# A change to a kernel

A Trainium2 kernel in raw Bass. Each change is traced through the code before it is run; then its result is given, and at the end why.

## The inputs

From the reference program:

~~~python
D_MODEL = 1024
BATCH = 1
SEQ = 256
DEPTH = 2
CHUNK = 64
EPS = 1e-6
ROPE_BASE = 10000.0
RET_HEADS = 4
RET_DIM = 128
RET_VDIM = 128
ATT_HEADS = 8
ATT_DIM = 64
ATT_LEFT_CHUNKS = 8
REL_CLIP = 128
REL_SIZE = CHUNK - 1 + REL_CLIP + 1
SB_HEADS = 16
SB_DIM = 64
SB_BLOCK = 128
N_EXPERTS = 16
N_GROUPS = 4
TOP_K = 2
D_EXPERT = 512
N_EVEN = (DEPTH + 1) // 2
N_ODD = DEPTH // 2
RET_W = RET_HEADS * RET_DIM
RET_VW = RET_HEADS * RET_VDIM
ATT_W = ATT_HEADS * ATT_DIM
EVEN_IN = 2 * RET_W + 2 * RET_VW + 3 * ATT_W
EVEN_MIX = RET_VW + ATT_W
EVEN_SPLITS = (RET_W, 2 * RET_W, 2 * RET_W + RET_VW, 2 * RET_W + 2 * RET_VW,
               2 * RET_W + 2 * RET_VW + ATT_W, 2 * RET_W + 2 * RET_VW + 2 * ATT_W)
SB_W = SB_HEADS * SB_DIM
ODD_IN = 3 * SB_W
HEAD_DIM = 64
N_A_LAYERS = DEPTH // 2
N_B_LAYERS = DEPTH - N_A_LAYERS
MEM_LEN = 256
MEM_HEADS = 4
MEM_W = MEM_HEADS * HEAD_DIM
RWKV_HEADS = (D_MODEL - MEM_W) // HEAD_DIM
RWKV_W = RWKV_HEADS * HEAD_DIM
BLOCK = 128
def setup_inputs(seed=0):
    out = dict(first_inputs(seed))
    for name, value in second_inputs(seed + 1).items():
        if name != "x":
            out[name + "_2"] = value
    return out
def setup_inputs(seed=0):
    import zlib
    import numpy as np
    out = dict(_drawn_inputs(seed))
    spreads = {}
    factors = {'att_q_norm_g': 8.0,
     'att_k_norm_g': 3.64,
     'ffn_pre_norm_2': 4.765,
     'mix_norm_2': 3.517,
     'ffn_post_norm_2': 5.769,
     'mem_norm_2': 8.0,
     'mem_q_norm_2': 8.0,
     'mem_k_norm_2': 8.0,
     'a_w_up_2': 5.368,
     'a_a0_2': 3.176,
     'a_kk_scale_2': 64.0,
     'a_k_a_2': 6.016,
     'a_lnx_g_2': 52.633,
     'a_lnx_b_2': 64.0,
     'b_q_norm_2': 8.0,
     'kv_norm_2': 22.355,
     'kv_k_norm_2': 21.697,
     'rel_bias_2': 17.36}
    for name, (base, spread) in spreads.items():
        noise = np.random.default_rng([zlib.crc32(name.encode()), seed]).standard_normal(out[name].shape)
        drawn = base * np.exp(spread * noise) if base else spread * noise
        out[name] = __import__('jax').numpy.asarray(drawn.astype(out[name].dtype))
    for name, factor in factors.items():
        out[name] = (out[name] * factor).astype(out[name].dtype)
    return out
~~~

## The kernel

This version passes the check below. Parts that the changes do not touch are left out, as marked.

~~~python
from contextlib import ExitStack
import math
import numpy as np
import concourse.bass as bass
from concourse import mybir
F32 = mybir.dt.float32
F32R = mybir.dt.float32r
BF16 = mybir.dt.bfloat16
U32 = mybir.dt.uint32
ALU = mybir.AluOpType
ACT = mybir.ActivationFunctionType
AX = mybir.AxisListType
P = 128
T = 256
NT = T // P
D = 1024
KD = D // P
# ... lines 18 to 20 left out
RAW = 3
PIECE = 2048
# ... lines 23 to 83 left out
class Plan:
    def __init__(self):
        self.pieces = []
        self.held = [None] * RAW
        self.loads = [0] * RAW
        self.slot = 0
        self.ada_order = []
# ... lines 91 to 97 stand in the diff
        self.pieces.append(dict(kind=kind, what=what, slot=s, after=[self.held[s]], landed=16 * self.loads[s]))
        self.held[s] = free
        self.slot = (s + 1) % RAW
    def rwkv(self):
        self.pieces.append(dict(kind="rwkv", what=0, slot=0, after=[self.held[0], self.held[1]], landed=0))
        self.held[0] = self.held[1] = ("rwkv_over", 1)
        self.slot = 2
    def ada(self, row, third):
# ... lines 106 to 127 stand in the diff
        order.append(("down", n - 1))
        for kind, c in order:
            self.split += 1
            self.add(kind, (name, c), ("w_lo", self.split))
        self.swi_chunks += n
def plan():
# ... lines 134 to 149 left out
    p.swiglu("pre1", FFN_CHUNKS)
    p.gemm("mem1", 512)
    p.gemm("b_q", D)
    p.gemm("b_out", D, 512)
    p.swiglu("post1", FFN_CHUNKS)
# ... lines 155 to 160 stand in the diff
         "n_mem1", "n_mix1", "n_post1"]
JOB_BASE = {"att": 0, "mem0": 16, "mem1": 24, "dil": 32}
def build(nc, a, out):
    ctx = ExitStack()
    with ctx:
# ... lines 166 to 168 left out
        def sem(name):
            if name not in sems:
                sems[name] = ctx.enter_context(nc.semaphore(name))
            return sems[name]
        scratch_bias = nc.dram_tensor("bias_rows", [20, 512], F32, kind="Internal").ap()
        ring = sb("ring", [P, RAW * PIECE])
        w_hi = sb("w_hi", [P, RAW, PIECE], F32R)
        w_lo = sb("w_lo", [P, RAW, PIECE], F32R)
        h_hi = sb("h_hi", [P, KD, T], F32R)
        h_lo = sb("h_lo", [P, KD, T], F32R)
# ... lines 179 to 195 left out
        def bank(b, n=1):
            return psum[:, b, :] if n == 1 else psum[:, b:b + n, :].rearrange("p b n -> p (b n)")
# ... lines 198 to 207 left out
        for nm, w in (("ident", 128), ("ones", 128), ("neg_from", 128), ("neg_ones", 128), ("chunk_incl", 128),
                      ("head_ones", 128), ("head_cols", 2), ("lower", 16)):
# ... lines 210 to 212 left out
        hT = view(HT, KD, T)
# ... lines 214 to 217 left out
        def piece(n):
            s = PL.pieces[n]["slot"]
            return ring[:, s * PIECE:(s + 1) * PIECE]
# ... lines 221 to 243 left out
        NSHIFT = {"n_even": mcols[:, 0, 0, :], "n_moe0": mcols[:, 0, 2, :], "n_odd": mcols[:, 1, 0, :],
# ... lines 245 to 334 left out
        JOBS = {"att": [("att", h, t) for h in range(8) for t in range(NT)],
# ... lines 336 to 338 left out
        def gemm_dst(name, c):
            lo = 512 * c
# ... lines 341 to 380 left out
        def _(sp):
# ... lines 382 to 391 left out
            def load(n, src, k):
                s = PL.pieces[n]["slot"]
                sp.dma_start(piece(n).rearrange("p (k n) -> p k n", k=k), src).then_inc(sem(f"landed{s}"), 16)
            def static_piece(n):
                pc = PL.pieces[n]
# ... lines 397 to 424 left out
            def ada_half(t, h, before):
                src = ada_1[:, t, h, :]
                sp.wait_ge(sem("ada_used"), ADA_PIECES + before)
                sp.dma_start(ada1, src).then_inc(sem("ada1_landed"), 16)
            def moe(name):
                s = PL.swi[name]
                layer, first = int(name[-1]), s["first"]
# ... lines 432 to 437 left out
                with sp.Fori(0, loops - 1) as i:
                    for q in range(4):
                        r = 2 + 3 * q
                        for j, (kind, e, half) in enumerate((("gate", 2 * i + 2 + (q + 1) // 2, (q + 1) % 2),
# ... lines 442 to 444 left out
                            sp.wait_ge(sem("w_lo"), s["split"] + 12 * i + 12 + r + j - 2)
# ... lines 446 to 472 left out
        def _(pl):
            pl.dma_start(cact[:, :], a["c"].rearrange("a (p t) -> p (a t)", t=KD)).then_inc(sem("c_in"), 16)
            pl.dma_start(x[:, :, :], a["x"].rearrange("a (t p) d -> p (a t) d", p=P)).then_inc(sem("x_in"), 16)
            pl.dma_start(keep[:, :], a["c_keep"]).then_inc(sem("keep_in"), 16)
            pl.dma_start(gcols[:, :, :], a["gain_cols"].rearrange("p (n k) -> p n k", k=KD)).then_inc(sem("cols_in"), 16)
# ... lines 478 to 495 left out
            pl.dma_start(view(WORK, 2176), a["c_even"]).then_inc(sem("even_in"), 16)
# ... lines 497 to 500 left out
            def toeplitz(dst, row, t):
# ... lines 502 to 508 stand in the diff
                    toeplitz(bias_att(h, t), h, t).then_inc(sem("bias_in"), 16)
            pl.dma_start(anti, a["c_anti"]).then_inc(sem("anti_in"), 16)
            pl.wait_ge(sem("bias_in"), 256)
            pl.wait_ge(sem("even_in"), 16)
# ... lines 513 to 523 left out
            pl.wait_ge(sem("norm_T"), 4 * (NORMS.index("n_mix0") + 1))
            pl.wait_ge(sem("heads_ok"), 3)
            pl.dma_start(rw_reset, a["c_reset"]).then_inc(sem("reset_in"), 16)
            pl.wait_ge(sem("x_new"), 7)
# ... lines 528 to 534 stand in the diff
                        toeplitz(bias_dil(g, h, t), 8 + 4 * g + h, t).then_inc(sem("bias2_in"), 16)
# ... lines 536 to 538 left out
        def blocks_tok(src, tiles, dst):
# ... lines 540 to 562 left out
        TR_BASE, n = {}, 0
        for nm, bl in TRS.items():
            TR_BASE[nm] = n
            n += len(bl)
        def tr_counts(nm):
            e = TR_BASE[nm] + len(TRS[nm])
# ... lines 569 to 576 stand in the diff
                for i, (srcs, _) in enumerate(TRS[nm]):
                    B = TR_BASE[nm] + i
                    e = B - 4
                    if e >= 0:
                        pe.wait_ge(sem("tr_act" if e % 2 == 0 else "tr_dve"), e // 2 + 1)
# ... lines 582 to 584 left out
            def transposed(nm):
                na, nd = tr_counts(nm)
                if na > 0:
                    pe.wait_ge(sem("tr_act"), na)
                if nd > 0:
                    pe.wait_ge(sem("tr_dve"), nd)
            def norm(nm):
# ... lines 592 to 600 left out
                pe.wait_ge(sem("norm_act"), 4 * (n + 1))
# ... lines 602 to 607 stand in the diff
                    if G >= 4:
                        for e in EVAC[G - 4]:
                            pe.wait_ge(sem(e[0]), e[1])
# ... lines 611 to 631 stand in the diff
                def zero_products(start):
# ... lines 633 to 635 left out
                        m.then_inc(sem("sums_done"), 1)
# ... lines 637 to 643 stand in the diff
                            pe.matmul(o, wh[:, k, fs], h_hi[:, k, :], start=k == 0, stop=False)
                            pe.matmul(o, wh[:, k, fs], h_lo[:, k, :], start=False, stop=False)
                            m = pe.matmul(o, wl[:, k, fs], h_hi[:, k, :], start=False, stop=k == KD - 1)
                    m.then_inc(sem("w_used"), 1)
# ... lines 648 to 654 stand in the diff
                            ts = slice(P * t, P * t + P)
                            for h in range(2):
                                o, hs = bank(2 * t + h), slice(512 * h, 512 * h + 512)
                                for lhs, rhs in ((hh, wh), (hh, wl), (hl, wh)):
                                    m = pe.matmul(o, lhs[:, f, ts], rhs[:, f, hs], start=False, stop=False,
                                                  skip_group_check=True)
                    m.then_inc(sem("w_used"), 1)
# ... lines 662 to 668 stand in the diff
                with pe.Fori(0, loops) as i:
# ... lines 670 to 680 left out
            def attention(kind, *ready):
                for r in ready:
                    pe.wait_ge(sem(r[0]), r[1])
                jobs, base = JOBS[kind], JOB_BASE[kind]
# ... lines 685 to 742 left out
            pe.wait_ge(sem("ada_used"), KD)
# ... lines 744 to 906 left out
            for g in range(3):
# ... lines 908 to 920 left out
                for l in range(5):
# ... lines 922 to 928 left out
                    for s in range(2):
# ... lines 930 to 932 left out
                        for m4 in range(4):
                            cols = slice(P * m4, P * m4 + P)
# ... lines 935 to 948 left out
            for c in range(4):
# ... lines 950 to 968 left out
                for i in range(6):
                    cols = slice(P * i, P * i + P)
# ... lines 971 to 976 left out
            for i in range(7):
# ... lines 978 to 988 left out
                if i >= 1:
# ... lines 990 to 993 left out
                    pair = slice(P * i1, P * i1 + P)
# ... lines 995 to 1024 left out
        def _(act):
# ... lines 1026 to 1030 left out
            def norm(nm):
# ... lines 1032 to 1047 left out
                for j in (0, 1, 4, 5):
                    b = j // 2
                    act.wait_ge(sem("norm_T"), 4 * n + b + 1)
                    shift = NSHIFT[nm][:, j:j + 1] if nm in NSHIFT else 0.0
                    act.activation(hT[:, j, :], bank(b)[:, T * (j % 2):T * (j % 2) + T], ACT.Identity, bias=shift,
# ... lines 1053 to 1064 stand in the diff
                        act.activation(d, ps[:, 0:d.shape[1]], ACT.Copy).then_inc(sem("ev_act"), 1)
                    elif kind == "feat":
                        act.activation(flat(dst[:, 0:2, :]), ps, ACT.Copy,
                                       scale=0.125 if c < 2 else 1.0).then_inc(sem("ev_act"), 1)
                    elif kind == "kv":
# ... lines 1070 to 1076 stand in the diff
                                act.wait_ge(sem("shift_mixed"), n - 3)
# ... lines 1078 to 1083 stand in the diff
                    if B % 2 == 0:
                        act.wait_ge(sem("tr_done"), B + 1)
                        act.activation(dst, bank(4 + B % 4)[:, 0:P * len(srcs)], ACT.Copy).then_inc(sem("tr_act"), 1)
            def heads(n):
# ... lines 1088 to 1109 stand in the diff
                s = PL.swi[nm]
                G0, U0 = s["base"], s["split"]
                def chunk(c, q, n, split):
                    act.wait_ge(sem("w_used"), U0 + n + 1)
                    act.wait_ge(sem("hid_ready"), max(G0 + c, 1) if isinstance(c, int) else G0 + c)
                    act.activation(flat(hid[q % 2]), bank(4 + 2 * (q % 2)), ACT.Silu).then_inc(sem("silu_done"), 1)
# ... lines 1116 to 1121 stand in the diff
                with act.Fori(0, loops) as i:
                    for q in range(4):
                        chunk(4 * i + q + 1, q + 1, 12 * i + 3 * q + 2,
                              lambda j: split_piece(nm, 3 * q + 2 + j, 12 * i + 3 * q + 2 + j, i))
# ... lines 1126 to 1128 left out
            def attention(kind):
                jobs, base = JOBS[kind], JOB_BASE[kind]
                for j in range(len(jobs) + 1):
                    J = base + j
                    if j < len(jobs):
# ... lines 1134 to 1139 left out
                        dst = att_p[:, j % 2, :].rearrange("p (s n) -> p s n", n=T)[:, 0:len(segs), 0:n]
# ... lines 1141 to 1154 left out
            def modulation(layer):
# ... lines 1156 to 1162 stand in the diff
            act.activation(proj_e[:, :, 1536:2048], proj_e[:, :, 1536:2048], ACT.Silu).then_inc(sem("even_gate"), 1)
            modulation(0)
            transposes("ret_qk")
            for h in range(4):
                act.wait_ge(sem("ret_pv"), h + 1)
                act.activation(xn[:, :, P * h:P * h + P], bank(2 + h % 2)[:, 0:T].rearrange("p (t n) -> p t n", t=NT),
                               ACT.Copy).then_inc(sem("ret_moved"), 1)
            heads(0)
# ... lines 1171 to 1191 stand in the diff
                    h = s_
# ... lines 1193 to 1198 left out
                if s_ >= 1:
                    h = s_ - 1
                    act.wait_ge(sem("sb_sums"), h + 1)
# ... lines 1202 to 1222 stand in the diff
            attention("mem0")
# ... lines 1224 to 1250 left out
            for g in range(3):
                for l in range(5):
                    for s in range(2):
# ... lines 1254 to 1257 left out
                        act.activation(flat(t_x[s]), bank(3 * s), ACT.Copy).then_inc(sem("rw_x"), 1)
                    if l == 0:
                        for s in range(2):
# ... lines 1261 to 1263 left out
                            for e in range(2):
                                o = P * i + 64 * e
                                m = act.activation(U[:, :, o:o + 64], src[:, e, :, 64 * e:64 * e + 64], ACT.Copy)
                            m.then_inc(sem("rw_u"), 1)
            for c in range(4):
                t, rows = c // 2, slice(64 * (c % 2), 64 * (c % 2) + 64)
                act.wait_ge(sem("rw_y_ps"), c + 1)
# ... lines 1271 to 1303 stand in the diff
            done = [0]
# ... lines 1305 to 1308 left out
            def norm(nm):
# ... lines 1310 to 1317 left out
                for j in (2, 3, 6, 7):
                    b = j // 2
                    dve.wait_ge(sem("norm_T"), 4 * n + b + 1)
                    if nm in NSHIFT:
                        m = dve.tensor_scalar(hT[:, j, :], bank(b)[:, T * (j % 2):T * (j % 2) + T], NGAIN[nm][:, j:j + 1],
                                              NSHIFT[nm][:, j:j + 1], ALU.mult, ALU.add)
                    else:
                        m = dve.tensor_scalar(hT[:, j, :], bank(b)[:, T * (j % 2):T * (j % 2) + T], NGAIN[nm][:, j:j + 1], None, ALU.mult)
# ... lines 1326 to 1338 stand in the diff
                        d = dst[:, 1, :]
                        dve.tensor_copy(d, ps[:, 0:d.shape[1]]).then_inc(sem("ev_dve"), 1)
                    elif kind == "feat":
                        dve.tensor_scalar(flat(dst[:, 2:4, :]), ps, 0.125 if c < 2 else 1.0, None, ALU.mult)\
                           .then_inc(sem("ev_dve"), 1)
                    elif kind == "kv":
                        for lo, hi, d, o in KV_PARTS[c]:
                            m = dve.tensor_copy(d[:, 1, o:o + hi - lo], ps[:, lo:hi])
                        m.then_inc(sem("ev_dve"), 1)
                    elif kind == "shift":
                        for f in range(4):
                            n = 4 * c + f
                            dve.wait_ge(sem("shift_mu"), n - n % 2 + 2)
                            m = dve.scalar_tensor_tensor(
                                out=F[:, n, :], in0=bank(pair + f // 2)[:, T * (f % 2):T * (f % 2) + T],
                                scalar=omu[:, n:n + 1], in1=sh_tmp[n % 4][:, 0:T], op0=ALU.mult, op1=ALU.add)
                            m.then_inc(sem("shift_mixed"), 1)
                    else:
                        cols = slice(512 * c, 512 * c + 512)
                        both = psum[:, pair:pair + 2, :]
                        if kind == "resid_g":
                            row = grow[dst[0]][0][:, cols].unsqueeze(1)
                            step(dve.tensor_tensor(xn[:, :, cols], both, bc(row, [P, NT, 512]), ALU.mult))
                            m = dve.tensor_tensor(x[:, :, cols], x[:, :, cols], xn[:, :, cols], ALU.add)
                        else:
                            m = dve.tensor_tensor(x[:, :, cols], x[:, :, cols], both, ALU.add)
                        if c == 1:
# ... lines 1366 to 1371 stand in the diff
                    if B % 2 == 1:
                        dve.wait_ge(sem("tr_done"), B + 1)
                        dve.tensor_copy(dst, bank(4 + B % 4)[:, 0:P * len(srcs)]).then_inc(sem("tr_dve"), 1)
            def heads(n, parts, width, gains, scale=1.0):
# ... lines 1376 to 1400 left out
            def attention(kind):
                jobs, base = JOBS[kind], JOB_BASE[kind]
                for j in range(len(jobs) + 2):
# ... lines 1404 to 1414 left out
                    if j >= 2:
# ... lines 1416 to 1418 left out
                        step(dve.reciprocal(erec[:, j % 2:j % 2 + 1], esum[:, (j - 2) % 4:(j - 2) % 4 + 1]))
# ... lines 1420 to 1432 stand in the diff
            def swiglu(nm):
                s = PL.swi[nm]
                G0, U0 = s["base"], s["split"]
# ... lines 1436 to 1438 left out
                def product(c, q, n, e):
                    dve.wait_ge(sem("silu_done"), G0 + c + 2)
                    dve.wait_ge(sem("w_used"), U0 + n + 1)
# ... lines 1442 to 1452 left out
                def ada_part(i, q):
                    dve.wait_ge(sem("ada1_landed"), 32 * i + 16 * q + 16)
                    half = acc[:, q * ADA_HALF:(q + 1) * ADA_HALF]
                    dve.scalar_tensor_tensor(out=half, in0=ada1, scalar=csilu[:, bass.ds(i, 1)], in1=half,
                                             op0=ALU.mult, op1=ALU.add).then_inc(sem("ada_used"), 1)
# ... lines 1458 to 1484 left out
                dve.wait_ge(sem("sums_done"), s["no"] + 1)
# ... lines 1486 to 1504 left out
            def ada_piece(n):
                no, row, third = PL.ada_order[n]
                dve.wait_ge(sem(f"landed{PL.pieces[no]['slot']}"), PL.pieces[no]["landed"])
                if row > 0:
                    dve.wait_ge(sem("ada_used"), n if third == 0 else n - 1)
                dve.scalar_tensor_tensor(out=acc_0[third], in0=piece(no), scalar=csilu[:, row:row + 1], in1=acc_0[third],
                                         op0=ALU.mult, op1=ALU.add).then_inc(sem("ada_used"), 1)
# ... lines 1512 to 1514 left out
            dve.tensor_tensor(view(WORK + 4768, 512)[0:12, :], bank(7)[0:12, :], view(WORK + 2176, 4, 512)[0:12, 3, :],
                              ALU.add).then_inc(sem("bias_rows"), 1)
            dve.wait_ge(sem("cols_in"), 80)
            dve.tensor_scalar(omu[:, :], rcols[:, 0:SHIFT_TILES], -1.0, 1.0, ALU.mult, ALU.add).then_inc(sem("hid_ready"), 1)
            dve.wait_ge(sem("silu_done"), 1)
            dve.wait_ge(sem("ada_b_in"), 48)
            for n in range(KD):
# ... lines 1522 to 1528 stand in the diff
            dve.wait_ge(sem("ev_act"), 7)
            dve.wait_ge(sem("ev_dve"), 7)
            dve.wait_ge(sem("even_in"), 16)
# ... lines 1532 to 1562 left out
            dve.tensor_tensor(xn[:, :, 0:512], xn[:, :, 0:512], proj_e[:, :, 1536:2048], ALU.mult)\
# ... lines 1564 to 1570 stand in the diff
                sel, cmp_, eq = rt[:, 32:64], rt[:, 64:192], rt[:, 192:320]
                rank, pick, gs = rt[:, 320:352], rt[:, 352:384], rt[:, 384:392]
                gpick, tot = rt[:, 392:400], rt[:, 400:402]
                step(dve.tensor_tensor(sel.rearrange("p (t e) -> p t e", t=NT), rt_sc.rearrange("p (t e) -> p t e", t=NT),
                                       bc(router_b[:, :].unsqueeze(1), [P, NT, NE]), ALU.add))
                def ranks(v, groups, out_):
                    n = 16 * groups
                    v3 = v.rearrange("p (g e) -> p g e", e=4)
                    other = bc(v3.unsqueeze(2), [P, groups, 4, 4])
                    own = bc(v3.unsqueeze(3), [P, groups, 4, 4])
# ... lines 1581 to 1604 left out
                for b in range(1, 8, 2):
                    dve.wait_ge(sem("comb_ps"), 8 * layer + b + 1)
# ... lines 1607 to 1619 stand in the diff
                if s_ < 16:
# ... lines 1621 to 1624 left out
                    dve.scalar_tensor_tensor(out=sb_sp[h % 2], in0=bank(h % 2)[:, 0:384], scalar=0.0, in1=sb_abs[h % 2],
                                             op0=ALU.max, op1=ALU.add).then_inc(sem("sb_soft"), 1)
# ... lines 1627 to 1638 left out
                if s_ >= 2:
                    h = s_ - 2
                    dve.wait_ge(sem("sb_pv"), h + 1)
# ... lines 1642 to 1659 stand in the diff
                    dve.wait_ge(sem(e[0]), e[1])
                mk = [mem_kv[:, t, 0:256].rearrange("p (h d) -> p h d", h=4) for t in range(NT)]
                dve.wait_ge(sem("norm_T"), 4 * (NORMS.index(f"n_mem{q}") + 1))
                heads(n, mk, 64, [(0, 4, 4 + q, 1.0)])
# ... lines 1664 to 1670 stand in the diff
            gemm("a_in")
# ... lines 1672 to 1674 left out
            for e in moved("a_in", 5):
                dve.wait_ge(sem(e[0]), e[1])
            mq = [q_mem_a[:, t, :].rearrange("p (h d) -> p h d", h=4) for t in range(NT)]
            dve.wait_ge(sem("norm_T"), 4 * (NORMS.index("n_mix0") + 1))
# ... lines 1679 to 1748 left out
            dve.wait_ge(sem("tr_act"), tr_counts("rw_v")[0])
            dve.wait_ge(sem("tr_act"), tr_counts("rw_k")[0])
# ... lines 1751 to 1767 left out
            for c in range(4):
# ... lines 1769 to 1772 left out
                dve.tensor_tensor(Z, bank(0, 2)[:, 0:768], U[:, t, :], ALU.add).then_inc(sem("rw_z"), 1)
# ... lines 1774 to 1839 left out
            step(dve.tensor_tensor(y_r, y_r, yc, ALU.add))
            dve.wait_ge(sem("rw_gate"), 1)
# ... lines 1842 to 1854 stand in the diff
            dve.wait_ge(sem("norm_T"), 4 * (NORMS.index("n_kv") + 1))
            heads(4, [kd[:, t, :].rearrange("p (h d) -> p h d", h=12) for t in range(NT)], 64, [(0, 12, 7, 1.0)])
            dve.memset(tiny[:, 160:161], 0.0).then_inc(sem("heads_ok"), 1)
# ... lines 1858 to 1869 stand in the diff
            dve.wait_ge(sem("norm_T"), 4 * (NORMS.index("n_mix1") + 1))
            heads(6, [q_d[:, t, :].rearrange("p (h d) -> p h d", h=16) for t in range(NT)], 64,
                  [(0, 12, 6, 0.125), (12, 16, 3, 0.125)])
            dve.memset(tiny[:, 160:161], 0.0).then_inc(sem("heads_ok"), 1)
# ... lines 1874 to 1884 stand in the diff
            "ffn_post_w_out_2", "mem_w_kv_2", "a_w_in_2", "a_w_up_2", "a_a_up_2", "a_g_up_2", "a_w_out_2", "b_w_q_2",
            "b_w_out_2", "kv_w_2", "rel_bias_2", "a_lnx_g_2", "a_lnx_b_2", "router_b"]
def kernel(**inputs):
# ... lines 1888 to 1891 left out
    def cols(v):
# ... lines 1893 to 1913 left out
~~~

## The check

Each version is built for the chip and then run in the instruction-level simulator with its race detector on. The run must end, and the outputs must be finite and agree with the reference within bounds. A version can fail by a data race, a semaphore race, a deadlock, NaN or inf, wrong values, a read of memory that it has not written, or a refusal by the build. The simulator fills memory that was never written with NaN and refuses most reads of bytes that still belong to an earlier tile. The race detector takes semaphore waits and drains, with what follows from them, as order. Queue order serves between TensorE's matmuls and transposes, except in the row-tile case below; on another engine it does not order a compute instruction's write after an earlier compute instruction's read, whatever the distance. It also counts as data races, when nothing orders them, two engines on one PSUM bank and 32-partition quadrant, reads included; two matmuls from different row tiles of one tiling mode into one bank and quadrant; and two Pool instructions in which different Q7 cores both read or both write the same 16 partitions, the cores being counted from each operand's start partition. A wait on an engine's compute instruction covers its earlier compute instructions. Most reads of SBUF or PSUM bytes last written under another tensor's name are refused, padding included.

## Change 1, to the kernel above

~~~diff
--- before.py
+++ after.py
@@ -91,7 +91,7 @@
         self.gemms = {}
         self.done_at = []
         self.swi = {}
-        self.gemm_chunks = self.gemm_pieces = self.swi_chunks = self.split = 0
+        self.gemm_chunks = self.swi_chunks = self.split = 0
     def add(self, kind, what, free):
         s = self.slot
         self.loads[s] += 1
@@ -106,22 +106,24 @@
         self.ada_order.append((len(self.pieces), row, third))
         self.add("ada", ADA_PER_ROW * row + third, ("ada_used", len(self.ada_order)))
     def gemm(self, name, width, cols=256, between=()):
-        g = dict(base=self.gemm_chunks, n=-(-width // 512), width=width, pieces=[], cols=cols)
+        g = dict(base=self.gemm_chunks, n=-(-width // 512), width=width, pieces=[], cols=cols, split=self.split)
         between = list(between)
         for o in range(0, width, cols):
-            self.gemm_pieces += 1
+            self.split += 1
             g["pieces"].append(len(self.pieces))
-            self.add("gemm", (name, o), ("gemm_done", self.gemm_pieces))
+            self.add("gemm", (name, o), ("w_lo", self.split))
             if between:
                 self.ada(*between.pop(0))
             if (o + cols) % 512 == 0 or o + cols >= width:
-                self.done_at.append(self.gemm_pieces)
+                self.done_at.append(self.split)
         for part in between:
             self.ada(*part)
         self.gemm_chunks += g["n"]
         self.gemms[name] = g
     def swiglu(self, name, n):
-        self.swi[name] = dict(base=self.swi_chunks, n=n, first=len(self.pieces), no=len(self.swi), split=self.split)
+        first = len(self.pieces)
+        self.swi[name] = dict(base=self.swi_chunks, n=n, first=first, no=len(self.swi), split=self.split,
+                              pieces=list(range(first, first + 3 * n)))
         order = [("gate", 0), ("up", 0)]
         for c in range(1, n):
             order += [("gate", c), ("up", c), ("down", c - 1)]
@@ -155,6 +157,13 @@
     return p
 PL = plan()
 SWIGLUS = list(PL.swi)
+STAGES = {**PL.gemms, **PL.swi}
+SPLITS = {"n_even": 4, "even_mix": 4, "n_moe0": 4, "n_odd": 4, "odd_mix": 4, "n_moe1": 4, "n_pre0": 4, "n_mem0": 4,
+          "n_mix0": 4, "a_mix": 4, "n_post0": 4, "n_kv": 4, "n_pre1": 4, "n_mem1": 4, "n_mix1": 4, "b_mix": 2,
+          "n_post1": 4}
+SPLIT_BASE = {nm: sum(list(SPLITS.values())[:i]) for i, nm in enumerate(SPLITS)}
+SPLIT_OF = {"even_in": "n_even", "even_out": "even_mix", "odd_in": "n_odd", "odd_out": "odd_mix", "mem0": "n_mem0",
+            "a_in": "n_mix0", "a_out": "a_mix", "kv": "n_kv", "mem1": "n_mem1", "b_q": "n_mix1", "b_out": "b_mix"}
 HT, XN, PROJ, ROWS, WORK = 0, 2048, 4096, 11264, 15360
 POOL = 24576
 NORMS = ["n_even", "n_moe0", "n_odd", "n_moe1", "n_pre0", "n_mem0", "n_mix0", "n_post0", "n_kv", "n_pre1",
@@ -502,7 +511,7 @@
                 n = P * (t + 1)
                 src = bass.AP(tensor=scratch_bias.tensor, offset=row * 512 + 128 - P * t, ap=[[1, P], [1, n]])
                 return pl.dma_start(dst, src)
-            pl.wait_ge(sem("gemm_done"), PL.done_at[PL.gemms["even_in"]["base"] + 6])
+            pl.wait_ge(sem("w_used"), PL.done_at[PL.gemms["even_in"]["base"] + 6])
             pl.wait_ge(sem("mod_rows"), 1)
             for h in range(8):
                 for t in range(NT):
@@ -528,7 +537,7 @@
             pl.dma_start(memx, a["mem_2"].rearrange("a (t p) d -> p (a t) d", p=P)).then_inc(sem("mem_in"), 16)
             pl.wait_ge(sem("x_new"), 8)
             pl.wait_ge(sem("heads_ok"), 5)
-            pl.wait_ge(sem("gemm_done"), PL.done_at[PL.gemms["b_q"]["base"]])
+            pl.wait_ge(sem("w_used"), PL.done_at[PL.gemms["b_q"]["base"]])
             for g in range(3):
                 for h in range(4):
                     for t in range(NT):
@@ -569,8 +578,6 @@
             return (e + 1) // 2, e // 2
         @block.tensor
         def _(pe):
-            def landed(n):
-                pe.wait_ge(sem(f"landed{PL.pieces[n]['slot']}"), PL.pieces[n]["landed"])
             def transposes(nm, *ready):
                 for r in ready:
                     pe.wait_ge(sem(r[0]), r[1])
@@ -602,6 +609,8 @@
                 pe.wait_ge(sem("norm_dve"), 4 * (n + 1))
             def gemm(nm):
                 g = PL.gemms[nm]
+                split = SPLIT_OF[nm]
+                pe.wait_ge(sem("h_split_lo"), SPLIT_BASE[split] + SPLITS[split])
                 for c in range(g["n"]):
                     G = g["base"] + c
                     kind = gemm_dst(nm, c)[0]
@@ -611,21 +620,20 @@
                     pair, cols = 2 * (G % 4), g["cols"]
                     ks = PIECE // cols
                     for o in range(512 * c, min(512 * c + 512, g["width"]), cols):
-                        no = g["pieces"][o // cols]
-                        landed(no)
-                        wt = piece(no).rearrange("p (k n) -> p k n", k=ks)
+                        n = g["split"] + o // cols
+                        pe.wait_ge(sem("w_lo"), n + 1)
+                        wh, wl = (w[:, n % 3, :].rearrange("p (k n) -> p k n", k=ks) for w in (w_hi, w_lo))
                         lo = o - 512 * c
-                        if kind in ("feat", "shift"):
-                            for f in range(2):
-                                dst = bank(pair + lo // 256)[:, T * f:T * f + T]
-                                for k in range(ks):
-                                    m = pe.matmul(dst, wt[:, k, P * f:P * f + P], hT[:, k, :], start=k == 0, stop=k == ks - 1)
-                        else:
-                            for t in range(NT):
-                                for k in range(ks):
-                                    m = pe.matmul(bank(pair + t)[:, lo:lo + cols], hT[:, k, P * t:P * t + P], wt[:, k, :],
-                                                  start=k == 0, stop=k == ks - 1)
-                        m.then_inc(sem("gemm_done"), 1)
+                        for f in range(2):
+                            fs = slice(P * f, P * f + P)
+                            dst = bank(pair + lo // 256)[:, T * f:T * f + T] if kind in ("feat", "shift") else \
+                                bank(pair + f)[:, lo:lo + cols]
+                            for k in range(ks):
+                                for q, (wt, ht) in enumerate(((wh, h_hi), (wh, h_lo), (wl, h_hi))):
+                                    lhs, rhs = (wt[:, k, fs], ht[:, k, :]) if kind in ("feat", "shift") else \
+                                        (ht[:, k, fs], wt[:, k, :])
+                                    m = pe.matmul(dst, lhs, rhs, start=k == 0 and q == 0, stop=k == ks - 1 and q == 2)
+                        m.then_inc(sem("w_used"), 1)
             def swiglu(nm):
                 s = PL.swi[nm]
                 G0, U0 = s["base"], s["split"]
@@ -637,7 +645,7 @@
                 def gate_up(c, q, n, j, r):
                     pe.wait_ge(sem("w_lo"), U0 + n + 1)
                     pe.wait_ge(sem("silu_done" if j == 0 else "hid_ready"), max(G0 + c, 1) if isinstance(c, int) else G0 + c)
-                    wh, wl = (w[:, r, :].rearrange("p (k n) -> p k n", k=KD) for w in (w_hi, w_lo))
+                    wh, wl = (w[:, (U0 + r) % 3, :].rearrange("p (k n) -> p k n", k=KD) for w in (w_hi, w_lo))
                     for f in range(2):
                         for k in range(KD):
                             o, fs = bank(4 + 2 * (q % 2) + j)[:, T * f:T * f + T], slice(P * f, P * f + P)
@@ -648,7 +656,7 @@
                 def down(c, q, n, r):
                     pe.wait_ge(sem("w_lo"), U0 + n + 1)
                     pe.wait_ge(sem("hid_ready"), G0 + c + 2)
-                    wh, wl = (w[:, r, :].rearrange("p (k n) -> p k n", n=D) for w in (w_hi, w_lo))
+                    wh, wl = (w[:, (U0 + r) % 3, :].rearrange("p (k n) -> p k n", n=D) for w in (w_hi, w_lo))
                     hh, hl = hid_hi[:, q % 2], hid_lo[:, q % 2]
                     for f in range(2):
                         for t in range(NT):
@@ -662,7 +670,7 @@
                 if XSEEN["n_" + nm] > 0:
                     pe.wait_ge(sem("x_new"), XSEEN["n_" + nm])
                 zero_products(True)
-                pe.wait_ge(sem("h_split_lo"), 4 * (s["no"] + 1))
+                pe.wait_ge(sem("h_split_lo"), SPLIT_BASE["n_" + nm] + 4)
                 gate_up(0, 0, 0, 0, 0)
                 gate_up(0, 0, 1, 1, 1)
                 loops = (s["n"] - 1) // 4
@@ -1053,12 +1061,16 @@
                                    scale=NGAIN[nm][:, j:j + 1]).then_inc(sem("norm_act"), 1)
             def gemm(nm):
                 g = PL.gemms[nm]
+                count = len(g["pieces"])
+                for k in range(1, min(3, count)):
+                    split_piece(nm, k, k)
                 for c in range(g["n"]):
                     G = g["base"] + c
                     kind, dst = gemm_dst(nm, c)
-                    if kind.startswith("resid"):
-                        continue
-                    act.wait_ge(sem("gemm_done"), PL.done_at[G])
+                    if 2 * c + 3 < count:
+                        split_piece(nm, 2 * c + 3, 2 * c + 3)
+                    if not kind.startswith("resid"):
+                        act.wait_ge(sem("w_used"), PL.done_at[G])
                     ps = bank(2 * (G % 4))
                     if kind == "copy":
                         d = dst[:, 0, :]
@@ -1070,7 +1082,7 @@
                         for lo, hi, d, o in KV_PARTS[c]:
                             m = act.activation(d[:, 0, o:o + hi - lo], ps[:, lo:hi], ACT.Copy)
                         m.then_inc(sem("ev_act"), 1)
-                    else:
+                    elif kind == "shift":
                         for f in range(4):
                             n = 4 * c + f
                             if n > 3:
@@ -1078,6 +1090,8 @@
                             tmp = sh_tmp[n % 4]
                             act.activation(tmp[:, 1:T + 1], bank(2 * (G % 4) + f // 2)[:, T * (f % 2):T * (f % 2) + T],
                                            ACT.Copy, scale=rcols[:, n:n + 1]).then_inc(sem("shift_mu"), 1)
+                    if 2 * c + 4 < count:
+                        split_piece(nm, 2 * c + 4, 2 * c + 4)
             def transposes(nm):
                 for i, (srcs, dst) in enumerate(TRS[nm]):
                     B = TR_BASE[nm] + i
@@ -1088,22 +1102,23 @@
                 act.wait_ge(sem("heads_var"), n + 1)
                 act.activation(hrstd, hvar, ACT.Sqrt).then_inc(sem("heads_rstd"), 1)
             def split_piece(nm, r, n, turn=0):
-                s = PL.swi[nm]
-                pc = PL.pieces[s["first"] + r]
+                s = STAGES[nm]
+                pc = PL.pieces[s["pieces"][r]]
                 act.wait_ge(sem(f"landed{pc['slot']}"), pc["landed"] + 64 * turn)
                 if not isinstance(n, int) or s["split"] + n > 2:
                     act.wait_ge(sem("w_used"), s["split"] + n - 2)
-                act.activation(w_hi[:, r % 3, :], piece(s["first"] + r), ACT.Copy).then_inc(sem("w_split_hi"), 1)
-            def before(nm):
-                split_piece(nm, 0, 0)
-                split_piece(nm, 1, 1)
+                act.activation(w_hi[:, (s["split"] + r) % 3, :], piece(s["pieces"][r]), ACT.Copy)\
+                   .then_inc(sem("w_split_hi"), 1)
             def split_h(nm):
-                n = NORMS.index("n_" + nm)
-                for b in (0, 2, 1, 3):
-                    if b == 0:
-                        act.wait_ge(sem("norm_act"), 4 * (n + 1))
-                    if b == 1:
-                        act.wait_ge(sem("norm_dve"), 4 * (n + 1))
+                if nm.startswith("n_"):
+                    n = NORMS.index(nm)
+                    own, other = [(b, "norm_act", 4 * n + 4) for b in (0, 2)], [(b, "norm_dve", 4 * n + 4) for b in (1, 3)]
+                else:
+                    n = TR_BASE[nm]
+                    own, other = ([(b, ("tr_act", "tr_dve")[(n + b) % 2], (n + b) // 2 + 1)
+                                   for b in range(SPLITS[nm]) if (n + b) % 2 == e] for e in range(2))
+                for b, written, count in own + other:
+                    act.wait_ge(sem(written), count)
                     act.activation(h_hi[:, 2 * b:2 * b + 2, :], hT[:, 2 * b:2 * b + 2, :], ACT.Copy)\
                        .then_inc(sem("h_split_hi"), 1)
             def swiglu(nm):
@@ -1116,6 +1131,7 @@
                     split(3)
                     split(4)
                     split(5)
+                split_piece(nm, 1, 1)
                 split_piece(nm, 2, 2)
                 chunk(0, 0, 0, lambda j: split_piece(nm, j, j) if j < 5 else None)
                 loops = (s["n"] - 1) // 4
@@ -1156,7 +1172,9 @@
                 act.wait_ge(sem("mod_rows"), layer + 1)
                 for j in range(2):
                     act.activation(grow[layer][j], bank(2 * j, 2), ACT.Copy).then_inc(sem("mod_rows_in"), 1)
+            split_piece("even_in", 0, 0)
             norm("n_even")
+            split_h("n_even")
             gemm("even_in")
             act.wait_ge(sem("ev_act"), 7)
             act.wait_ge(sem("ev_dve"), 7)
@@ -1171,21 +1189,26 @@
             heads(1)
             transposes("att_qk")
             attention("att")
+            split_piece("even_out", 0, 0)
             transposes("even_mix")
+            split_h("even_mix")
+            gemm("even_out")
             def router(layer):
                 act.wait_ge(sem("router_ps"), layer + 1)
                 act.activation(rt_sc, bank(4)[:, 0:2 * NE], ACT.Sigmoid).then_inc(sem("router_sig"), 1)
                 for b in range(0, 8, 2):
                     act.wait_ge(sem("comb_ps"), 8 * layer + b + 1)
                     act.activation(flat(comb_b[:, 2 * b:2 * b + 2, :]), bank(b), ACT.Copy).then_inc(sem("comb_act"), 1)
-            before("moe0")
+            split_piece("moe0", 0, 0)
             norm("n_moe0")
-            split_h("moe0")
+            split_h("n_moe0")
             router(0)
             swiglu("moe0")
             act.wait_ge(sem("x_new"), 2)
             modulation(1)
+            split_piece("odd_in", 0, 0)
             norm("n_odd")
+            split_h("n_odd")
             gemm("odd_in")
             for s_ in range(17):
                 if s_ < 16:
@@ -1202,21 +1225,28 @@
                     if h > 1:
                         act.wait_ge(sem("sb_pv"), h - 1)
                     act.activation(sb_a[h % 2], bank(2 + h % 2)[:, 0:384], ACT.Exp).then_inc(sem("sb_exp"), 1)
+            split_piece("odd_out", 0, 0)
             transposes("odd_mix")
-            before("moe1")
+            split_h("odd_mix")
+            gemm("odd_out")
+            split_piece("moe1", 0, 0)
             norm("n_moe1")
-            split_h("moe1")
+            split_h("n_moe1")
             router(1)
             swiglu("moe1")
-            before("pre0")
+            split_piece("pre0", 0, 0)
             norm("n_pre0")
-            split_h("pre0")
+            split_h("n_pre0")
             swiglu("pre0")
+            split_piece("mem0", 0, 0)
             norm("n_mem0")
+            split_h("n_mem0")
             gemm("mem0")
             heads(2)
             transposes("mem0_k")
+            split_piece("a_in", 0, 0)
             norm("n_mix0")
+            split_h("n_mix0")
             gemm("a_in")
             heads(3)
             transposes("mem0_q")
@@ -1271,33 +1301,45 @@
                 act.activation(y_r[rows, t, :], bank(2, 2)[rows, 0:768], ACT.Copy).then_inc(sem("rw_y"), 1)
             act.wait_ge(sem("rw_yvar"), 1)
             act.activation(hrstd, hvar, ACT.Sqrt).then_inc(sem("rw_yrstd"), 1)
+            split_piece("a_out", 0, 0)
             transposes("a_mix")
-            before("post0")
+            split_h("a_mix")
+            gemm("a_out")
+            split_piece("post0", 0, 0)
             norm("n_post0")
-            split_h("post0")
+            split_h("n_post0")
             swiglu("post0")
+            split_piece("kv", 0, 0)
             norm("n_kv")
+            split_h("n_kv")
             gemm("kv")
             heads(4)
             transposes("kd")
-            before("pre1")
+            split_piece("pre1", 0, 0)
             norm("n_pre1")
-            split_h("pre1")
+            split_h("n_pre1")
             swiglu("pre1")
+            split_piece("mem1", 0, 0)
             norm("n_mem1")
+            split_h("n_mem1")
             gemm("mem1")
             heads(5)
             transposes("mem1_k")
+            split_piece("b_q", 0, 0)
             norm("n_mix1")
+            split_h("n_mix1")
             gemm("b_q")
             heads(6)
             transposes("dil_q")
             attention("mem1")
             attention("dil")
+            split_piece("b_out", 0, 0)
             transposes("b_mix")
-            before("post1")
+            split_h("b_mix")
+            gemm("b_out")
+            split_piece("post1", 0, 0)
             norm("n_post1")
-            split_h("post1")
+            split_h("n_post1")
             swiglu("post1")
         @block.vector
         def _(dve):
@@ -1326,13 +1368,15 @@
                     m.then_inc(sem("norm_dve"), 1)
             def gemm(nm):
                 g = PL.gemms[nm]
+                count = len(g["pieces"])
+                for k in range(1, min(3, count)):
+                    split_piece(nm, k, k)
                 for c in range(g["n"]):
                     G = g["base"] + c
                     kind, dst = gemm_dst(nm, c)
-                    if nm == "even_in":
-                        for n in range(KD + 2 * c, KD + 2 * c + 2):
-                            ada_piece(n)
-                    dve.wait_ge(sem("gemm_done"), PL.done_at[G])
+                    if 2 * c + 3 < count:
+                        split_piece(nm, 2 * c + 3, 2 * c + 3)
+                    dve.wait_ge(sem("w_used"), PL.done_at[G])
                     pair = 2 * (G % 4)
                     ps = bank(pair + 1)
                     if kind == "copy":
@@ -1366,6 +1410,8 @@
                             m.then_inc(sem("x_new"), 1)
                         else:
                             m.then_inc(sem("resid_first"), 1)
+                    if 2 * c + 4 < count:
+                        split_piece(nm, 2 * c + 4, 2 * c + 4)
             def transposes(nm):
                 for i, (srcs, dst) in enumerate(TRS[nm]):
                     B = TR_BASE[nm] + i
@@ -1420,13 +1466,20 @@
                         dve.tensor_scalar(o, bank(6 + j % 2)[:, 0:64], erec[:, j % 2:j % 2 + 1], None, ALU.mult)\
                            .then_inc(sem("att_o"), 1)
             def split_piece(nm, r, n):
-                s = PL.swi[nm]
+                s = STAGES[nm]
+                slot = (s["split"] + r) % 3
                 dve.wait_ge(sem("w_split_hi"), s["split"] + n + 1)
-                dve.tensor_tensor(w_lo[:, r % 3, :], piece(s["first"] + r), w_hi[:, r % 3, :].bitcast(F32),
+                dve.tensor_tensor(w_lo[:, slot, :], piece(s["pieces"][r]), w_hi[:, slot, :].bitcast(F32),
                                   ALU.subtract).then_inc(sem("w_lo"), 1)
+                if nm == "even_in":
+                    ada_piece(KD + n)
             def split_h(nm):
-                for i, b in enumerate((0, 2, 1, 3)):
-                    dve.wait_ge(sem("h_split_hi"), 4 * PL.swi[nm]["no"] + i + 1)
+                if nm.startswith("n_"):
+                    order = (0, 2, 1, 3)
+                else:
+                    order = sorted(range(SPLITS[nm]), key=lambda b: (TR_BASE[nm] + b) % 2)
+                for i, b in enumerate(order):
+                    dve.wait_ge(sem("h_split_hi"), SPLIT_BASE[nm] + i + 1)
                     dve.tensor_tensor(h_lo[:, 2 * b:2 * b + 2, :], hT[:, 2 * b:2 * b + 2, :],
                                       h_hi[:, 2 * b:2 * b + 2, :].bitcast(F32), ALU.subtract)\
                        .then_inc(sem("h_split_lo"), 1)
@@ -1522,7 +1575,9 @@
                 ada_piece(n)
             mod_cols(0, (0,), 1)
             dve.wait_ge(sem("keep_in"), 16)
+            split_piece("even_in", 0, 0)
             norm("n_even")
+            split_h("n_even")
             gemm("even_in")
             for n in range(KD + 14, ADA_PIECES):
                 ada_piece(n)
@@ -1564,7 +1619,9 @@
                .then_inc(sem("even_mixed"), 1)
             transposes("att_qk")
             attention("att")
+            split_piece("even_out", 0, 0)
             transposes("even_mix")
+            split_h("even_mix")
             gemm("even_out")
             def router(layer):
                 dve.wait_ge(sem("router_sig"), layer + 1)
@@ -1607,13 +1664,15 @@
                     dve.tensor_copy(flat(comb_b[:, 2 * b:2 * b + 2, :]), bank(b)).then_inc(sem("comb_dve"), 1)
             split_piece("moe0", 0, 0)
             norm("n_moe0")
-            split_h("moe0")
+            split_h("n_moe0")
             router(0)
             dve.memset(tiny[:, 160:161], 0.0).then_inc(sem("moe_ready"), 1)
             swiglu("moe0")
             mod_cols(1, (0, 1), 3)
             dve.wait_ge(sem("mod_rows_in"), 4)
+            split_piece("odd_in", 0, 0)
             norm("n_odd")
+            split_h("n_odd")
             gemm("odd_in")
             step(dve.memset(sb_zero, 0.0))
             for s_ in range(18):
@@ -1642,18 +1701,22 @@
                     dve.tensor_copy(xn[:, :, 64 * h:64 * h + 64],
                                     bank(4 + h % 2)[:, 0:128].rearrange("p (t d) -> p t d", t=NT))\
                        .then_inc(sem("sb_out"), 1)
+            split_piece("odd_out", 0, 0)
             transposes("odd_mix")
+            split_h("odd_mix")
             gemm("odd_out")
             split_piece("moe1", 0, 0)
             norm("n_moe1")
-            split_h("moe1")
+            split_h("n_moe1")
             router(1)
             swiglu("moe1")
             split_piece("pre0", 0, 0)
             norm("n_pre0")
-            split_h("pre0")
+            split_h("n_pre0")
             swiglu("pre0")
+            split_piece("mem0", 0, 0)
             norm("n_mem0")
+            split_h("n_mem0")
             gemm("mem0")
             def mem_keys(n, q):
                 for e in moved(f"mem{q}", 0):
@@ -1664,7 +1727,9 @@
                 dve.tensor_copy(mem_v, mem_kv[:, :, 256:512]).then_inc(sem("heads_ok"), 1)
                 transposes(f"mem{q}_k")
             mem_keys(2, 0)
+            split_piece("a_in", 0, 0)
             norm("n_mix0")
+            split_h("n_mix0")
             for z in sh_tmp:
                 m = dve.memset(z[:, 0:1], 0.0)
             step(m)
@@ -1842,13 +1907,17 @@
             step(dve.tensor_tensor(y_r, y_r, gate, ALU.mult))
             dve.memset(tiny[:, 161:162], 0.0).then_inc(sem("rwkv_over"), 1)
             dve.memset(tiny[:, 160:161], 0.0).then_inc(sem("rw_out"), 1)
+            split_piece("a_out", 0, 0)
             transposes("a_mix")
+            split_h("a_mix")
             gemm("a_out")
             split_piece("post0", 0, 0)
             norm("n_post0")
-            split_h("post0")
+            split_h("n_post0")
             swiglu("post0")
+            split_piece("kv", 0, 0)
             norm("n_kv")
+            split_h("n_kv")
             gemm("kv")
             for e in moved("kv", 2):
                 dve.wait_ge(sem(e[0]), e[1])
@@ -1858,12 +1927,16 @@
             transposes("kd")
             split_piece("pre1", 0, 0)
             norm("n_pre1")
-            split_h("pre1")
+            split_h("n_pre1")
             swiglu("pre1")
+            split_piece("mem1", 0, 0)
             norm("n_mem1")
+            split_h("n_mem1")
             gemm("mem1")
             mem_keys(5, 1)
+            split_piece("b_q", 0, 0)
             norm("n_mix1")
+            split_h("n_mix1")
             gemm("b_q")
             for e in moved("b_q", 1):
                 dve.wait_ge(sem(e[0]), e[1])
@@ -1874,11 +1947,13 @@
             transposes("dil_q")
             attention("mem1")
             attention("dil")
+            split_piece("b_out", 0, 0)
             transposes("b_mix")
+            split_h("b_mix")
             gemm("b_out")
             split_piece("post1", 0, 0)
             norm("n_post1")
-            split_h("post1")
+            split_h("n_post1")
             swiglu("post1")
 _WEIGHTS = ["x", "c", "ada_w", "ada_b", "even_w_in", "even_w_out", "odd_w_in", "odd_w_out", "router_w", "exp_w_gate",
             "exp_w_up", "exp_w_down", "mem_2", "ffn_pre_w_in_2", "ffn_pre_w_out_2", "ffn_post_w_in_2",
~~~

### Trace

1. Hunks in order.
- Plan: `gemm_pieces` goes. Gemm pieces count in `self.split`, are freed by `("w_lo", self.split)`, and `done_at` holds split counts. `swi` gains `pieces`.
- Tables `STAGES`, `SPLITS`, `SPLIT_BASE`, `SPLIT_OF` are added.
- Pool: two `gemm_done` waits become `w_used`.
- PE: `landed` is removed. `gemm` waits `h_split_lo` and `w_lo`, runs three F32R products and increments `w_used`. Swiglu slots become `(U0 + r) % 3`.
- ACT: `gemm` splits pieces and no longer skips residual stages; `split_h` takes norms or mixes; `before` becomes one `split_piece`.
- DVE: the same, with `ada_piece(KD + n)` moved into `split_piece`.

2. Numbering. `even_in` is 3584 wide, so 14 pieces numbered 1..14; `done_at` is 2, 4, ..., 14. PE increments `w_used` once per piece in gemm and swiglu alike, in plan order, so `w_used` and `split` agree across stages. A swiglu has 2 + 3(n-1) + 1 = 3n pieces, matching `range(first, first + 3 * n)`.

3. Does the w slot agree on three engines? PE gemm: `n = g["split"] + o // cols`, slot `n % 3`. ACT and DVE: `(s["split"] + r) % 3`. Equal. In swiglu the old index was `r` itself on PE and `r % 3` on ACT and DVE; all now add the base. A loop turn advances 12, a multiple of 3, so the static slot stays right. `landed + 64 * turn` is 4 loads per slot per turn, also right.

4. Is w_hi overwritten too early? Piece 3 of even_in: ACT waits `w_used >= 1`, PE being done with piece 0. PE had waited `w_lo >= 1`, so DVE's read of w_hi is over too. DVE writes w_lo after `w_split_hi >= 4`, which carries the same order. Piece 0 of a later stage waits `split - 2`, the global piece three back. Closed by `act.wait_ge(sem("w_used"), s["split"] + n - 2)`.

5. Ring reuse: SP waits on `w_lo`, which comes after DVE's read and, through `w_split_hi`, after ACT's. PE reads the ring here no more. The rwkv entry takes the releases of slots 0 and 1, now `w_lo` counts. A direct ring writer after a_in would follow the `w_used` wait of the last chunk, which implies all w_lo.

6. Trips of even_in. Ring order is g0, a8, g1, a9, g2, a10. DVE does split 0, ada 8, norm, split_h, split 1, ada 9, split 2, ada 10, and at c=0 split 3, ada 11. That is the ring's order. Could g0 fail to land? It needs an ada piece freed, and `for n in range(KD)` has run. For c=0 ACT's split 3 needs w_used 1; PE piece 0 needs only w_lo 1 and the h splits. Both then wait for 2, evacuate, and split 4. At c=3, split 9 needs w_used 7, i.e. piece 6, whose w_lo came in c=2. At c=5, split 13; `2c+4 = 14` is skipped. At c=6 nothing is split. DVE calls ada 8..21, then `range(KD + 14, ADA_PIECES)`. No cycle. Ada 8 now precedes norm; mod_cols(0) has already run, and rows beyond 0 keep their `ada_used` waits.

7. Other gemm shapes. mem0, mem1: two pieces, 0 outside and 1 in the prologue. b_out: cols 512, two pieces, one per chunk; `o // cols` is 0 then 1, `ks = 4`, so k tiles 0..3, exactly the two blocks of `"b_mix": 2`. An odd piece count is covered as well, since 3+2c and 4+2c leave no gap.

8. Does a_in's shift exchange lock? ACT at n=4c+3 waits `shift_mixed >= 4c`, DVE's previous chunk. DVE reaches it after split 2(c-1)+3, which ACT issues before its own chunk c-1 work. DVE's split 2(c-1)+4 is done by ACT before chunk c. No loop.

9. h splits. For norms ACT does blocks 0, 2 after `norm_act 4n+4` and 1, 3 after `norm_dve`; DVE's order is (0, 2, 1, 3). For mixes, even B is counted by tr_act as B//2+1 and odd by tr_dve as B//2+1, agreeing with PE's `e // 2 + 1`. ACT takes parity 0 then 1; DVE's `sorted` yields the same. `SPLITS` follows the printed order of calls on both engines: n_even, even_mix, n_moe0, n_odd, ..., b_mix, n_post1. Which hT tiles a mix block fills is in `TRS`, left out; 512 columns per four sources suit two k tiles.

10. WAR on h_hi, h_lo, hT: can ACT write h_hi while PE still reads the former stage? The split follows norm_act or tr_act/tr_dve, which follow PE's norm_T or tr_done, issued after that gemm's matmuls. The Trainium skill (TensorE page) says matmuls complete in program order. hT rewriting by norm is after norm_T, after PE's gemm, which waited for every h_split_lo. Closed.

11. PSUM. The former guards stay: EVAC of G-4 before a pair, and evacuation after the chunk's full w_used. A mix's transposes use banks 4..7; the h_split_lo wait covers all of its evacuations before the gemm writes. Each destination is one group, start at k=0,q=0 and stop at the last, never interleaved. By the Trainium skill's PSUM page start clears the bank's bits, not data, so the finished neighbour half keeps its values.

12. Operands: both matmul inputs are F32R, output at most 512 fp32, as in swiglu. DVE subtracts SBUF operands through `bitcast(F32)`. On ACT a residual kind falls through every branch, as `else` became `elif kind == "shift"`. Hi/lo with three products keeps nearly fp32 accuracy.

13. Pool waits: w_used 14 covers even_in's last matmul, and b_q's first chunk likewise. Removed `landed` and `gemm_done` would matter only if an omitted line still used them; none printed does. `split_piece(nm, 1, 1)` moves into ACT's swiglu before 2, keeping order 0, 1, 2 against DVE's counts.

14. Weighing: no printed line leaves a fault. The riskiest new access is ACT's early write of w_hi for piece 0 of the next stage while PE may still run the last stage, closed by the `w_used` wait of step 4. What remains is omitted aliasing or a leftover name. The version is expected to pass.

Verdict before the run: it passes the check (chance of passing: 77 in 100).

### Result

The version passed the check.

## Why change 1 passed

A near version deadlocked:

~~~text
DeadlockException: Deadlock detected!
simulate(): machine quiescent with 53 timeline(s) still parked — deadlock:
  core 0 I-12501: parked on SemWait { wait: SyncWait { sync_type: semaphore, id: 100, ant_name: Some("landed0"), wait_mode: sem_ge_imm, wait_value: Some(240), wait_reg: None }, receive_overhead_ns: 4 }
  core 0 I-134: parked on SemWait { wait: SyncWait { sync_type: semaphore, id: 104, ant_name: Some("w_lo"), wait_mode: sem_ge_imm, wait_value: Some(16), wait_reg: None }, receive_overhead_ns: 0 }
[cut]
~~~

From that version to this one:

~~~diff
--- before.py
+++ after.py
@@ -1193,4 +1193,5 @@
             transposes("even_mix")
             split_h("even_mix")
+            gemm("even_out")
             def router(layer):
                 act.wait_ge(sem("router_ps"), layer + 1)
@@ -1228,4 +1229,5 @@
             transposes("odd_mix")
             split_h("odd_mix")
+            gemm("odd_out")
             split_piece("moe1", 0, 0)
             norm("n_moe1")
@@ -1303,4 +1305,5 @@
             transposes("a_mix")
             split_h("a_mix")
+            gemm("a_out")
             split_piece("post0", 0, 0)
             norm("n_post0")
@@ -1334,4 +1337,5 @@
             transposes("b_mix")
             split_h("b_mix")
+            gemm("b_out")
             split_piece("post1", 0, 0)
             norm("n_post1")
~~~

The risky place is ACT's part in the residual stages. Before the change ACT skipped them, because the PE read the ring itself. Now each piece passes through three engines. ACT writes `w_hi` and raises `w_split_hi`. DVE waits `s["split"] + n + 1`, subtracts and raises `w_lo`. The PE waits `n + 1`. ACT must therefore walk every piece of `even_out`, `odd_out`, `a_out` and `b_out`, although it evacuates nothing there. The calls such as `gemm("even_out")` on ACT do that.

The near version lacks these four calls. `even_in` takes splits 1 to 14, and `split_piece("even_out", 0, 0)` makes the 15th. ACT then passes on towards moe0. Nobody raises `w_split_hi` to 16, DVE stops, and the PE stays parked on `w_lo` 16. The `landed0` 240 wait is likely ACT at `split_piece("moe0", 0, 0)`: that load needs ring slots which only later `w_lo` counts release. The message does not name the engines.

The deciding rule is in the code: every counted piece needs one ACT split and one DVE split before the PE can use it. The printed calls now pair up on both engines in the same order, and `elif kind == "shift"` keeps ACT from evacuating residual chunks.

The trace in hindsight. The forecast was right. Steps 3, 4, 6 and 12 carry it: slots and `w_used` distances agree, and a residual kind falls through on ACT. No step says that ACT's four new residual `gemm` calls are what supply `w_split_hi` for pieces 1 to 3 of `even_out`, so the main liveness risk was covered only by the general walk.

Step 6 is false in "piece 6, whose w_lo came in c=2": `2 * c + 4` equals 6 at c=1. The conclusion stands, since that is earlier still.

Step 9 left the mix tiles in `TRS` open and step 14 left omitted aliasing and leftover names; the passing run shows no failure from them in the simulator. A chip was not run.

To carry over. When weight staging moves from one engine to a chain of engines, list every stage and check that each engine of the chain walks all its pieces, including stages in which that engine used to have no work.
